# A change to a kernel

A Trainium2 kernel in raw Bass. Each change is traced through the code before it is run; then its result is given, and at the end why.

## The inputs

From the reference program:

~~~python
D_MODEL = 2048
BATCH = 1
SEQ = 256
DEPTH = 1
N_META = 16
BLOCK = 128
PAD = BLOCK - N_META
EPS = 1e-6
NEG = -1e30
FOX_HEADS = 8
FOX_HEAD_DIM = D_MODEL // 16
FOX_WIDTH = FOX_HEADS * FOX_HEAD_DIM
CONV_CH = D_MODEL // 2
CONV_K = 3
GLA_HEADS = 4
GLA_DK = D_MODEL // 16
GLA_DV = D_MODEL // 8
GLA_RANK = 16
GLA_TAU = 16.0
D_FF = D_MODEL * 11 // 4
MLP_CONV_K = 3
SPLIT_SIZES = (FOX_WIDTH, FOX_WIDTH, FOX_WIDTH, FOX_HEADS,
               CONV_CH, CONV_CH, CONV_CH,
               GLA_HEADS * GLA_DK, GLA_HEADS * GLA_DK, GLA_HEADS * GLA_DV, GLA_HEADS * GLA_DV, GLA_RANK,
               D_MODEL, D_MODEL, D_MODEL)
N_IN = sum(SPLIT_SIZES)
SPLIT_POINTS = tuple(sum(SPLIT_SIZES[:i + 1]) for i in range(len(SPLIT_SIZES) - 1))
FOX_F_START = 3 * FOX_WIDTH
kernel_name = 'hybrid_fox_shortconv_gla_block'
_drawn_inputs = setup_inputs
def setup_inputs(seed: int = 0) -> dict:
    key = jax.random.key(seed)
    ks = jax.random.split(key, 20)
    def nrm(k, shape, scale):
        return jax.random.normal(k, shape, jnp.float32) * scale
    w_in = nrm(ks[3], (DEPTH, D_MODEL, N_IN), D_MODEL ** -0.5)
    w_in = w_in.at[:, :, FOX_F_START:FOX_F_START + FOX_HEADS].multiply(0.1)
    return {
        'x': nrm(ks[0], (BATCH, SEQ, D_MODEL), 1.0),
        'meta_tokens': nrm(ks[1], (N_META, D_MODEL), 1.0),
        'norm1_g': 1.0 + nrm(ks[2], (DEPTH, D_MODEL), 0.1),
        'w_in': w_in,
        'fox_b_f': 3.0 + nrm(ks[4], (DEPTH, FOX_HEADS), 0.1),
        'gate_b': nrm(ks[5], (DEPTH, 3 * D_MODEL), 0.01),
        'conv_w': nrm(ks[6], (DEPTH, CONV_K, CONV_CH), CONV_K ** -0.5),
        'gla_w_g2': nrm(ks[7], (DEPTH, GLA_RANK, GLA_HEADS * GLA_DK), GLA_RANK ** -0.5),
        'gla_b_g': nrm(ks[8], (DEPTH, GLA_HEADS * GLA_DK), 0.1),
        'gla_norm_g': 1.0 + nrm(ks[9], (DEPTH, GLA_HEADS * GLA_DV), 0.1),
        'w_a_o': nrm(ks[10], (DEPTH, FOX_WIDTH, D_MODEL), FOX_WIDTH ** -0.5),
        'w_b_o': nrm(ks[11], (DEPTH, CONV_CH, D_MODEL), CONV_CH ** -0.5),
        'w_c_o': nrm(ks[12], (DEPTH, GLA_HEADS * GLA_DV, D_MODEL), (GLA_HEADS * GLA_DV) ** -0.5),
        'w_o': nrm(ks[13], (DEPTH, D_MODEL, D_MODEL), D_MODEL ** -0.5),
        'norm2_g': 1.0 + nrm(ks[14], (DEPTH, D_MODEL), 0.1),
        'w_up': nrm(ks[15], (DEPTH, D_MODEL, 2 * D_FF), D_MODEL ** -0.5),
        'mlp_conv_w': nrm(ks[16], (DEPTH, MLP_CONV_K, 2 * D_FF), MLP_CONV_K ** -0.5),
        'w_down': nrm(ks[17], (DEPTH, D_FF, D_MODEL), D_FF ** -0.5),
        'final_norm_g': 1.0 + nrm(ks[18], (D_MODEL,), 0.1),
    }
def setup_inputs(seed=0):
    import zlib
    import numpy as np
    out = dict(_drawn_inputs(seed))
    spreads = {}
    factors = {'fox_b_f': 50.656, 'gate_b': 24.155, 'gla_b_g': 4.522}
    for name, (base, spread) in spreads.items():
        noise = np.random.default_rng([zlib.crc32(name.encode()), seed]).standard_normal(out[name].shape)
        drawn = base * np.exp(spread * noise) if base else spread * noise
        out[name] = __import__('jax').numpy.asarray(drawn.astype(out[name].dtype))
    for name, factor in factors.items():
        out[name] = (out[name] * factor).astype(out[name].dtype)
    return out
~~~

## The kernel

This version passes the check below. Parts that the changes do not touch are left out, as marked.

~~~python
from contextlib import ExitStack
import concourse.bass as bass
from concourse import mybir
ALU = mybir.AluOpType
ACT = mybir.ActivationFunctionType
F32 = mybir.dt.float32
F32R = mybir.dt.float32r
AX_X = mybir.AxisListType.X
P = 128
EPS = 1e-6
NEG = -1e30
SLOTS = 4
LOOK = 3
KJ = 4
COLS = 256
class Phase:
    def __init__(self, prev, trips, segments):
        self.trips, self.n = trips, sum(segments)
        self.base = prev.base + prev.trips * prev.n if prev else SLOTS
        self.land0 = [prev.land0[s] + prev.trips * prev.uses[s] for s in range(SLOTS)] if prev else [0] * SLOTS
        last = min(segments[-1], prev.segments[-1]) if prev else SLOTS
# ... lines 22 to 38 left out
def hybrid_layer(nc, x, meta_tokens, norm1_g, w_in, fox_b_f, gate_b, conv_w, gla_w_g2, gla_b_g,
                 gla_norm_g, w_a_o, w_b_o, w_c_o, w_o, norm2_g, w_up, mlp_conv_w, w_down,
                 final_norm_g, out):
    _, SEQ, D = x.shape
    META = meta_tokens.shape[0]
    T = META + SEQ
    KT = D // P
    FH = fox_b_f.shape[1]
    CONV_K, CH = conv_w.shape[1:]
    FW = w_a_o.shape[1]
    RANK, GK = gla_w_g2.shape[1:]
# ... lines 50 to 52 left out
    FT = DFF // P
# ... lines 54 to 59 stand in the diff
    NSB = T // SB
# ... lines 61 to 77 left out
    GT = Phase(BR, D // COLS, [4, 4, 4, 3, 3])
# ... lines 79 to 85 stand in the diff
    DN_SET = tuple(UP_SET[s] + UP.trips for s in range(2))
    with ExitStack() as ctx:
        def sem(name):
            return ctx.enter_context(nc.semaphore(name))
        keep = ExitStack()
        def sb(name, shape, dt=F32, scope=None):
# ... lines 92 to 99 stand in the diff
        hT = sb("hT", [P, KT, T])
        par = sb("par", [P, 3 * KT + 3 * KT + 8 + GH])
        cvw = sb("cvw", [P, CONV_K, CH // P])
# ... lines 103 to 108 stand in the diff
        newt = sb("newt", [P, T])
        rinv = newt
        rstd = sb("rstd", [P, T])
# ... lines 112 to 119 stand in the diff
        xl = sb("xl", [P, KT, T], F32R, xn_scope)
        narrow = ExitStack()
# ... lines 122 to 127 stand in the diff
        bo_l = sb("bo_l", [P, 3, BKT, NQ], F32R, br_out)
        tmp = ExitStack()
# ... lines 130 to 133 left out
        tmp.close()
        brt = ExitStack()
# ... lines 136 to 143 stand in the diff
        fk = sb("fk", [P, 2, T], F32, brt)
        fq = sb("fq", [P, 2, T], F32, brt)
        gqk = sb("gqk", [P, 2, T], F32, brt)
        gv = sb("gv", [P, 2, T], F32, brt)
        cneg = sb("cneg", [FH, 2, T], F32, brt)
        vtok = sb("vtok", [P, 2, 2, P], F32, brt)
        vtok0 = sb("vtok0", [META, 2, P], F32, brt)
# ... lines 151 to 158 stand in the diff
        kdtok = sb("kdtok", [P, P], F32, brt)
        kdtok0 = sb("kdtok0", [META, P], F32, brt)
        gvt = sb("gvt", [P, 2, DV], F32, brt)
# ... lines 162 to 170 left out
        kh = sb("kh", [P, 2, 7, P], F32, early)
        early.close()
# ... lines 173 to 179 stand in the diff
        pro = ExitStack()
# ... lines 181 to 205 left out
        sq3 = sb("sq3", [P, 2, SEQ])
# ... lines 207 to 210 left out
        set_free = [sem("set0_free"), sem("set1_free")]
# ... lines 212 to 214 left out
        narrow_in, narrow_hi, narrow_lo = sem("narrow_in"), sem("narrow_hi"), sem("narrow_lo")
# ... lines 216 to 218 left out
        const_set = sem("const_set")
# ... lines 220 to 227 left out
        b_ready = sem("b_ready")
        c_ready, ctok_ps, ctok_copied = sem("c_ready"), sem("ctok_ps"), sem("ctok_copied")
        bh_ready, eb_ready = sem("bh_ready"), sem("eb_ready")
        tri_sub, off_sub, tri_exp, off_exp = sem("tri_sub"), sem("off_sub"), sem("tri_exp"), sem("off_exp")
        kd_ready, off_ready, tri_ready, qe_ready = sem("kd_ready"), sem("off_ready"), sem("tri_ready"), sem("qe_ready")
        kd_ps, kdtok_ready, gv_ps, gvt_ready = sem("kd_ps"), sem("kdtok_ready"), sem("gv_ps"), sem("gvt_ready")
        off_ps, tri_ps, st0_ps, st1_ps = sem("off_ps"), sem("tri_ps"), sem("st0_ps"), sem("st1_ps")
        st0_ready, st1_ready, att_ready, go_ps, go_copied = (sem(n) for n in ("st0_ready", "st1_ready", "att_ready", "go_ps", "go_copied"))
# ... lines 236 to 248 stand in the diff
            return buf[:, s, j * COLS + n * P:j * COLS + (n + 1) * P]
# ... lines 250 to 261 left out
        def _(sp):
# ... lines 263 to 280 left out
            def load(ph, i, q, w, k0, col):
# ... lines 282 to 286 left out
                kts = KJ // parts
# ... lines 288 to 312 left out
            with sp.Fori(0, UP.trips) as i:
                for q in range(8):
                    load(UP, i, q, w_up[0], (q % 4) * KJ, i * COLS + (q // 4) * DFF)
# ... lines 316 to 324 stand in the diff
        @block.gpsimd
        def _(pool):
            nc.gpsimd.memset(ident[:], 0.0).then_inc(const_set, 1)
            pool.wait_ge(const_set, 1)
            nc.gpsimd.affine_select(out=ident[:], in_=ident[:], compare_op=ALU.not_equal, fill=1.0, base=0,
                                    pattern=[[-1, P]], channel_multiplier=1).then_inc(const_set, 1)
            nc.gpsimd.memset(nw[:], 0.0).then_inc(narrow_zero, 1)
            nc.gpsimd.memset(ones[:], 1.0).then_inc(const_set, 1)
# ... lines 333 to 337 left out
            pool.wait_ge(rs1_ready, 1)
# ... lines 339 to 346 stand in the diff
                                    pattern=[[0, META]], channel_multiplier=-1).then_inc(const_set, 1)
# ... lines 348 to 354 stand in the diff
        def _(act):
            def round_panel(ph, i, q):
                s = ph.slot(q)
                act.wait_ge(landed[s], ph.landed(i, q))
                act.wait_ge(panel_used, ph.before(i, q))
                nc.scalar.copy(hi[:, s, :], raw[:, s, :]).then_inc(hi_ready, 1)
            def pair_done(ph, i, q):
                act.wait_ge(panel_used, ph.panel(i, q) + 1)
            act.sem_inc(hi_ready, SLOTS)
            act.wait_ge(g1_ps, 1)
            nc.scalar.copy(g1[:], ps[:, 2, 0:KT]).then_inc(g1_ok, 1)
            act.wait_ge(g1_ok, 1)
            for pair in range(KT // 2):
# ... lines 368 to 371 left out
                nc.scalar.activation(sq1[:, buf], hT[:, 2 * pair:2 * pair + 2, :], ACT.Square).then_inc(xt_squared, 1)
# ... lines 373 to 379 stand in the diff
                round_panel(BR, 0, q)
            act.wait_ge(par_t, 1)
            nc.scalar.copy(par[:, KT:], ps[:, 2, KT:NPAR]).then_inc(par_ok, 1)
            nc.scalar.copy(cvw[:].rearrange("p k a -> p (k a)"), ps[:, 2, P:P + CONV_K * CH // P]).then_inc(par_ok, 1)
            nc.scalar.copy(mcw[:].rearrange("p k a -> p (k a)"), ps[:, 3, 0:CONV_K * 2 * FT]).then_inc(set_free[1], 1)
            act.wait_ge(stat_inv, 1)
            nc.scalar.activation(rstd[:], rinv[:], ACT.Sqrt).then_inc(stat_root, 1)
# ... lines 387 to 403 left out
            with act.Fori(0, BR.trips) as i:
                for q in range(BR.n):
# ... lines 406 to 415 left out
                    if q == 4:
                        act.wait_ge(off_sub, i + 1)
                        nc.scalar.activation(kd[:], kd[:], ACT.Exp, scale=-1.0)
                        for u in range(1, 8):
                            keys = kh[:, :, u - 1, 0:SB * u]
# ... lines 421 to 440 left out
                    if q == 17:
                        act.wait_ge(vt_ps, i + 1)
                        nc.scalar.copy(vtok[:].rearrange("p c h d -> p (c h d)"), AUX[2])
                        nc.scalar.copy(vtok0[:].rearrange("p h d -> p (h d)"), AUX[1][0:META, 0:2 * P]).then_inc(vtok_ready, 1)
                    if q == 18:
                        act.wait_ge(gstat_inv, i + 1)
                        nc.scalar.activation(rstd[:, 0:NQ], rinv[:, 0:NQ], ACT.Sqrt).then_inc(gstat_root, 1)
# ... lines 448 to 458 stand in the diff
                    if q == 25:
                        act.wait_ge(r_neg, i + 1)
                        nc.scalar.activation(sil[:], sil[:], ACT.Exp).then_inc(r_exp, 1)
                    if q in (26, 28):
                        h = (q - 26) // 2
                        act.wait_ge(pt_ps, i * 2 + (h + 1))
# ... lines 465 to 471 stand in the diff
                    if q == 30:
# ... lines 473 to 480 stand in the diff
                    if q in (3, 7, 11):
                        g = q // 4
                        act.wait_ge(set_free[g % 2], i * 3 + (GT_SET[g % 2] + (1 + g // 2)))
# ... lines 484 to 517 left out
            def down_trip(i, last):
                for q in range(DN.n):
                    if not (last and q + LOOK >= DN.n):
                        round_panel(DN, i, q + LOOK)
                    if q % 11 == 10:
                        pair = q // 11
                        act.wait_ge(set_free[pair], i + (DN_SET[pair] + 1))
                        nc.scalar.activation(sq3[:], h3[:], ACT.Square).then_inc(h3_squared, 1)
                        for n in range(2):
# ... lines 527 to 532 stand in the diff
            act.wait_ge(fst_inv, 1)
            nc.scalar.activation(tokst[:, 2, :], tokst[:, 1, :], ACT.Sqrt).then_inc(fst_root, 1)
        @block.vector
        def _(dve):
            chain = [0, 0, 0]
            def link(ins):
                chain[2] += 1
                ins.then_inc(vec, 1)
            def linked(i):
                dve.wait_ge(vec, i * chain[1] + (chain[0] + chain[2]))
            def trip(per):
                chain[1], chain[2] = per, 0
            def trips_done(trips):
                assert chain[1] == chain[2], chain
                chain[0] += trips * chain[1]
                chain[1] = chain[2] = 0
# ... lines 549 to 558 left out
            def root_step(i, n):
# ... lines 560 to 566 left out
                linked(i)
            def evacuate(dst, ph, i, q, st, n, a=0):
# ... lines 569 to 574 stand in the diff
                dve.wait_ge(xg_hi, pair + 1)
# ... lines 576 to 579 left out
            for pair in range(KT // 2):
                dve.wait_ge(xt_ps, pair + 1)
                at = 4 + 2 * (pair % 2)
# ... lines 583 to 590 stand in the diff
            link(nc.vector.tensor_scalar(var[:], ps[:, 1, 0:T], 1.0 / D, EPS, ALU.mult, ALU.add))
            linked(0)
# ... lines 593 to 628 left out
            nc.vector.tensor_tensor_scan(crow[:], fmin, flog, 0.0, ALU.add, ALU.subtract).then_inc(c_ready, 1)
            dve.wait_ge(z_log, 2)
# ... lines 631 to 650 stand in the diff
                                                          ALU.subtract)
# ... lines 652 to 713 left out
                    if q in (21, 22):
                        h = q - 21
                        S = AUX[1 + 2 * h]
                        dve.wait_ge(score_ps, i * 2 + (h + 1))
                        dve.wait_ge(ctok_copied, i + 1)
                        c1, c2 = ctok[:, 0, bass.ds(i * 2 + h, 1)], ctok[:, 1, bass.ds(i * 2 + h, 1)]
                        nc.vector.scalar_tensor_tensor(out=sc[:, h, META + P:T], in0=S[:, META + P:T], scalar=c2, in1=causal[:],
                                                       op0=ALU.add, op1=ALU.add)
                        nc.vector.tensor_scalar(sc[:, h, 0:META + P], S[:, 0:META + P], c2, None, ALU.add)
# ... lines 723 to 733 stand in the diff
                        for h in range(2):
# ... lines 735 to 741 stand in the diff
                        dve.wait_ge(set_free[1], i * BR_PER[1] + (BR_SET[1] + 3))
                        nc.vector.tensor_scalar(sil[:], gr, -1.0, 80.0, ALU.mult, ALU.min).then_inc(r_neg, 1)
                    if q == 26:
                        dve.wait_ge(r_exp, i + 1)
# ... lines 746 to 750 left out
                        nc.vector.tensor_tensor(sil[:], sil[:], on, ALU.mult).then_inc(oc_full, 1)
                    if q == 28:
                        dve.wait_ge(oc_hi, i + 1)
                        nc.vector.tensor_tensor(bo_l[:, 2, bass.ds(i * 2, 2), :], sil[:],
                                                bo_h[:, 2, bass.ds(i * 2, 2), :].bitcast(F32), ALU.subtract)
# ... lines 756 to 762 stand in the diff
                        link(nc.vector.tensor_tensor(cc, cc, ch, ALU.mult))
# ... lines 764 to 778 left out
                    if q == 3:
                        pair_done(BR, i, q)
                        nc.vector.tensor_tensor(gqk[:, 1, :], ps[:, 1, 0:T], rs1[:], ALU.mult)
                        nc.vector.scalar_tensor_tensor(out=gqk[:, 0, :], in0=ps[:, 0, 0:T], scalar=float(P) ** -0.5, in1=rs1[:],
# ... lines 783 to 790 stand in the diff
                                     27: (cc, C0, NC), 31: (ch, C0, NC)}[q]
# ... lines 792 to 798 stand in the diff
                trips_done(BR.trips)
# ... lines 800 to 831 left out
            with dve.Fori(0, WO.trips) as i:
                for q in range(WO.n):
                    split_panel(WO, i, q + LOOK)
                    if q % 4 == 3:
                        pair = q // 4
                        at = bass.ds(i * 4 + 2 * pair, 2)
# ... lines 838 to 850 left out
            def up_trip(i, first):
# ... lines 852 to 858 stand in the diff
                        nc.vector.reciprocal(rinv[:, 0:NQ], var[:, 0:NQ]).then_inc(r2_inv, 1)
                    if first and q == 2:
                        dve.wait_ge(r2_root, 1)
                        nc.vector.tensor_tensor(newt[:, 0:NQ], rstd[:, 0:NQ], rstd[:, 0:NQ], ALU.mult).then_inc(r2_step, 1)
# ... lines 863 to 902 left out
            def copy_rows(pair, i, count):
                dve.wait_ge(yt_ps, count)
# ... lines 905 to 911 stand in the diff
                    if q == 4 and not first:
                        copy_rows(1, i - 1, i * 2)
                    if q == 15:
                        copy_rows(0, i, i * 2 + 1)
                    if q % 11 == 10:
                        pair = q // 11
# ... lines 918 to 940 stand in the diff
            link(nc.vector.scalar_tensor_tensor(out=tokst[:, 3, :], in0=tokst[:, 3, :], scalar=-0.5, in1=tokst[:, 0, :],
                                                op0=ALU.mult, op1=ALU.mult))
            linked(0)
# ... lines 944 to 967 stand in the diff
            pe.sem_inc(panel_used, SLOTS)
            def use_narrow(c):
                pe.wait_ge(xg_lo, 2 * (c + 1))
                pe.wait_ge(narrow_lo, 1)
# ... lines 972 to 1048 left out
            def gla_output(i):
# ... lines 1050 to 1052 left out
                for e in range(2):
# ... lines 1054 to 1056 left out
                    for c in range(2):
                        tok = slice(META + c * P, META + (c + 1) * P)
                        nc.tensor.matmul(o[:, tok], gvt[:, c, cols], att[:, tok], start=True, stop=False)
                        ins = nc.tensor.matmul(o[:, tok], state[:, c, cols], qe[:, tok], start=False, stop=True)
                ins.then_inc(go_ps, 1)
# ... lines 1062 to 1079 stand in the diff
                    pe.wait_ge(ctok_copied, i + 1)
                else:
                    pe.wait_ge(pt_copied, i * 2 + 1)
                t1 = T
                nc.tensor.transpose(AUX[0][:, 0:P], sc[:, h, META + P:T], ident[:])
                nc.tensor.transpose(AUX[0][:, P:2 * P], sc[:, h, META:META + P], ident[:])
# ... lines 1086 to 1093 stand in the diff
                nc.tensor.matmul(o[:, META + P:T], vtok[:, 1, h, :], pt[:, 0:P], start=True, stop=False)
                nc.tensor.matmul(o[:, META + P:T], vtok[:, 0, h, :], pt[:, P:2 * P], start=False, stop=False)
# ... lines 1096 to 1109 stand in the diff
                    if q == 14:
                        gla_output(i)
                    if q == 16:
# ... lines 1113 to 1116 left out
                        pe.wait_ge(set_free[0], i * BR_PER[0] + (BR_SET[0] + 2))
# ... lines 1118 to 1132 left out
            with pe.Fori(0, GT.trips) as i:
                for q in range(GT.n):
                    if q < 12:
                        g, kq = q // 4, q % 4
                        st, before = g % 2, g // 2
                        mv = x_window(kq * KJ, Q0, NQ)
                        last = 3
                    else:
                        g, kq = (q - 12) // 2, q % 2
                        st, before = (g + 1) % 2, 1 + (g + 1) // 2
                        mv = (lambda g, k0: lambda j: (bo_h[:, g, k0 + j, :], bo_l[:, g, k0 + j, :]))(g, kq * KJ)
                        last = 1
# ... lines 1145 to 1149 left out
            with pe.Fori(0, WO.trips) as i:
                for q in range(WO.n):
                    st, kq = q // 4, q % 4
# ... lines 1153 to 1157 left out
            def up_trip(i, first):
                for q in range(UP.n):
                    st, kq = q // 4, q % 4
                    if kq == 0:
                        pe.wait_ge(set_free[st], i + UP_SET[st])
# ... lines 1163 to 1169 stand in the diff
            with pe.Fori(1, UP.trips) as i:
                up_trip(i, False)
            def transpose_rows(pair, count):
                pe.wait_ge(h3_scaled, count)
                if not isinstance(count, int) or count > 1:
                    pe.wait_ge(yt_copied, count - 1)
# ... lines 1176 to 1180 left out
            def down_trip(i, first):
                for q in range(DN.n):
                    st, kq = q // 11, q % 11
# ... lines 1184 to 1193 left out
            down_trip(0, True)
# ... lines 1195 to 1203 stand in the diff
        'w_a_o', 'w_b_o', 'w_c_o', 'w_o', 'norm2_g', 'w_up', 'mlp_conv_w', 'w_down', 'final_norm_g']
# ... lines 1205 to 1219 left out
~~~

## The check

Each version is built for the chip and then run in the instruction-level simulator with its race detector on. The run must end, and the outputs must be finite and agree with the reference within bounds. A version can fail by a data race, a semaphore race, a deadlock, NaN or inf, wrong values, a read of memory that it has not written, or a refusal by the build. The simulator fills memory that was never written with NaN and refuses most reads of bytes that still belong to an earlier tile.

## Change 1, to the kernel above

~~~diff
--- before.py
+++ after.py
@@ -54,6 +54,7 @@
     BKT = FW // P
     Q0 = META - (CONV_K - 1)
     NQ = T - Q0
+    QM = META - Q0
     C0 = Q0 - (CONV_K - 1)
     NC = T - C0
     SB = 16
@@ -79,7 +80,7 @@
     WO = Phase(GT, D // COLS // 2, [4, 4])
     UP = Phase(WO, DFF // COLS, [4, 4])
     DN = Phase(UP, D // COLS // 2, [4, 4, 3, 4, 4, 3])
-    BR_SET, BR_PER = (1, 1), (5, 4)
+    BR_SET, BR_PER = (1, 1), (4, 4)
     GT_SET = tuple(BR_SET[s] + BR.trips * BR_PER[s] for s in range(2))
     WO_SET = tuple(GT_SET[s] + GT.trips * 3 for s in range(2))
     UP_SET = tuple(WO_SET[s] + WO.trips for s in range(2))
@@ -92,8 +93,8 @@
             return (scope or keep).enter_context(nc.sbuf_tensor(name, shape, dt))
         ps = ctx.enter_context(nc.psum_tensor("ps", [P, 8, 512], F32))
         AUX = [ps[:, 4 + b, :] for b in range(4)]
-        def pset(s, n, rows=P):
-            return ps[0:rows, 2 * s:2 * s + 2, 0:n]
+        def pset(s, n):
+            return ps[:, 4:7:2, 0:n] if s == 2 else ps[:, 2 * s:2 * s + 2, 0:n]
         raw = sb("raw", [P, SLOTS, KJ * COLS])
         hi = sb("hi", [P, SLOTS, KJ * COLS], F32R)
         lo = sb("lo", [P, SLOTS, KJ * COLS], F32R)
@@ -103,6 +104,7 @@
         mcw = sb("mcw", [P, CONV_K, 2 * FT])
         N1, N2, NF, GB, GN, BG = 0, KT, 2 * KT, 3 * KT, 6 * KT, 6 * KT + 8
         NPAR = BG + GH
+        ones_r = sb("ones_r", [32 + FH, P], F32R)
         ident = sb("ident", [P, P])
         ones = sb("ones", [P, P])
         var = sb("var", [P, T])
@@ -112,8 +114,8 @@
         rs1 = sb("rs1", [P, T])
         sqsum = rs1
         g1 = sb("g1", [P, KT])
+        warm = sb("warm", [P, 1])
         tokst = sb("tokst", [P, 4, 2])
-        wg2 = sb("wg2", [RANK, GK])
         bf = sb("bf", [FH, 1])
         xn_scope = ExitStack()
         xh = sb("xh", [P, KT, T], F32R, xn_scope)
@@ -122,6 +124,7 @@
         nw = sb("nw", [P, KT * SM_N + P - SM_N], F32, narrow)
         nw_h = sb("nw_h", [P, KT * SM_N + P - SM_N], F32R, narrow)
         nw_l = sb("nw_l", [P, KT * SM_N + P - SM_N], F32R, narrow)
+        wg2 = sb("wg2", [RANK, GK], F32, narrow)
         narrow.close()
         br_out = ExitStack()
         bo_h = sb("bo_h", [P, 3, BKT, NQ], F32R, br_out)
@@ -136,8 +139,9 @@
         ball = sb("ball", [P, GH, T], F32, brt)
         crow = sb("crow", [FH, T], F32, brt)
         ctok = sb("ctok", [P, 2, FH], F32, brt)
-        ctok0 = sb("ctok0", [META, FH], F32, brt)
+        ctok0 = sb("ctok0", [QM, FH], F32, brt)
         causal = sb("causal", [P, P], F32, brt)
+        causal0 = sb("causal0", [QM, META], F32, brt)
         blockd = sb("blockd", [P, T], F32, brt)
         every = sb("every", [P, P + SB], F32, brt)
         fv = sb("fv", [P, 2, T], F32, brt)
@@ -151,8 +155,11 @@
         nmax = sb("nmax", [P, 2, 3], F32, brt)
         psum_row = sb("psum_row", [P, 2, 3], F32, brt)
         pinv = sb("pinv", [P, 2, 3], F32, brt)
-        bh = sb("bh", [P, T], F32, brt)
-        eb = sb("eb", [P, T], F32, brt)
+        gates = ExitStack()
+        bh = sb("bh", [P, T], F32, gates)
+        eb = sb("eb", [P, T], F32, gates)
+        gates.close()
+        cst = sb("cst", [32 + FH, 2, T], F32R, brt)
         qh = sb("qh", [P, 2, 7, SB], F32, brt)
         kd = sb("kd", [P, META + P], F32, brt)
         qe = sb("qe", [P, T], F32, brt)
@@ -173,7 +180,7 @@
         late = ExitStack()
         sc = sb("sc", [P, 2, 432], F32, late)
         pt = sb("pt", [P, 384], F32, late)
-        pt0 = sb("pt0", [META, T], F32, late)
+        pt0 = sb("pt0", [META, 2 * P + QM], F32, late)
         osq = sb("osq", [P, 2, NQ], F32, late)
         sil = osq
         late.close()
@@ -236,13 +243,13 @@
         gstat_ps, gstat_inv, gstat_root = sem("gstat_ps"), sem("gstat_inv"), sem("gstat_root")
         cneg_ready, vt_ps, vtok_ready, score_ps = sem("cneg_ready"), sem("vt_ps"), sem("vtok_ready"), sem("score_ps")
         smax_ready, p_exp, p_ready, pt_ps, pt_copied, pv_ps = (sem(n) for n in ("smax_ready", "p_exp", "p_ready", "pt_ps", "pt_copied", "pv_ps"))
-        r_neg, r_exp, oc_full, oc_hi, oa_hi, ob_hi, bo_lo = (sem(n) for n in ("r_neg", "r_exp", "oc_full", "oc_hi", "oa_hi", "ob_hi", "bo_lo"))
+        r_neg, r_exp, oc_full, oc_hi, oa_hi, oa_lo, ob_full, ob_hi, bo_lo = (sem(n) for n in ("r_neg", "r_exp", "oc_full", "oc_hi", "oa_hi", "oa_lo", "ob_full", "ob_hi", "bo_lo"))
         mix_full, mix_hi, mix_lo = sem("mix_full"), sem("mix_hi"), sem("mix_lo")
         h2_hi, h2_lo, h2_squared, h2sq_sum = (sem(n) for n in ("h2_hi", "h2_lo", "h2_squared", "h2sq_sum"))
         r2_ps, r2_step, r2_inv, r2_root = sem("r2_ps"), sem("r2_step"), sem("r2_inv"), sem("r2_root")
         gate_conv, gate_silu, act_full, act_hi, act_lo = (sem(n) for n in ("gate_conv", "gate_silu", "act_full", "act_hi_ok", "act_lo_ok"))
         h3_scaled, h3_squared, yt_ps, yt_copied = (sem(n) for n in ("h3_scaled", "h3_squared", "yt_ps", "yt_copied"))
-        fst_sum, fst_ps, fst_inv, fst_root, y_scaled, y_out = (sem(n) for n in ("fst_sum", "fst_ps", "fst_inv", "fst_root", "y_scaled", "y_out"))
+        fst_ps, fst_inv, fst_root, y_scaled, y_out = (sem(n) for n in ("fst_ps", "fst_inv", "fst_root", "y_scaled", "y_out"))
         def panel(buf, s):
             return buf[:, s, :].rearrange("p (j n) -> p j n", j=KJ)
         def tiles(buf, s, j, n):
@@ -316,9 +323,9 @@
             with sp.Fori(0, DN.trips) as i:
                 for q in range(22):
                     load(DN, i, q, w_down[0], (q % 11) * KJ, i * (2 * COLS) + (q // 11) * COLS)
-            for b in range(2):
-                for h in range(2):
-                    sp.wait_ge(y_scaled, 2 * b + h + 1)
+            for h in range(2):
+                for b in range(2):
+                    sp.wait_ge(y_scaled, 2 * h + b + 1)
                     sp.dma_start(out[0, b * P:(b + 1) * P, h * (D // 2):(h + 1) * (D // 2)],
                                  ybuf[:, b, h * (D // 2):(h + 1) * (D // 2)]).then_inc(y_out, 16)
             sp.wait_ge(y_out, 64)
@@ -339,8 +346,11 @@
             pool.wait_ge(set_free[1], 1)
             nc.gpsimd.memset(kh[:], 0.0).then_inc(kh_zero, 1)
             nc.gpsimd.memset(causal[:], 0.0).then_inc(const_set, 1)
+            nc.gpsimd.memset(causal0[:], 0.0).then_inc(const_set, 1)
             nc.gpsimd.memset(blockd[:], 1.0).then_inc(const_set, 1)
-            pool.wait_ge(const_set, 5)
+            pool.wait_ge(const_set, 6)
+            nc.gpsimd.affine_select(out=causal0[:], in_=causal0[:], compare_op=ALU.is_ge, fill=NEG, base=Q0,
+                                    pattern=[[-1, META]], channel_multiplier=1).then_inc(const_set, 1)
             nc.gpsimd.affine_select(out=causal[:], in_=causal[:], compare_op=ALU.is_ge, fill=NEG, base=0,
                                     pattern=[[-1, P]], channel_multiplier=1).then_inc(const_set, 1)
             nc.gpsimd.affine_select(out=blockd[:, 0:META], in_=blockd[:, 0:META], compare_op=ALU.is_ge, fill=0.0, base=SB - 1,
@@ -348,7 +358,7 @@
             bd = chunk_subs(blockd[:])
             nc.gpsimd.affine_select(out=bd, in_=bd, compare_op=ALU.is_ge, fill=0.0, base=0,
                                     pattern=[[0, 2], [-SB, 8], [0, SB]], channel_multiplier=1).then_inc(const_set, 1)
-            pool.wait_ge(const_set, 8)
+            pool.wait_ge(const_set, 10)
             nc.gpsimd.affine_select(out=bd, in_=bd, compare_op=ALU.is_ge, fill=0.0, base=SB - 1,
                                     pattern=[[0, 2], [SB, 8], [0, SB]], channel_multiplier=-1).then_inc(const_set, 1)
         @block.scalar
@@ -373,7 +383,7 @@
                 for kt in (2 * pair, 2 * pair + 1):
                     ins = nc.scalar.activation(xh[:, kt, :], hT[:, kt, :], ACT.Copy, scale=g1[:, kt:kt + 1])
                 ins.then_inc(xg_hi, 1)
-                if pair == 4:
+                if pair == 3:
                     act.wait_ge(narrow_in, 32)
                     nc.scalar.copy(nw_h[:], nw[:]).then_inc(narrow_hi, 1)
             for q in range(LOOK):
@@ -448,11 +458,11 @@
                     if q == 21:
                         act.wait_ge(ctok_ps, i + 1)
                         nc.scalar.copy(ctok[:].rearrange("p b h -> p (b h)"), AUX[2][:, 0:2 * FH])
-                        nc.scalar.copy(ctok0[:], AUX[2][0:META, 2 * FH:3 * FH]).then_inc(ctok_copied, 1)
+                        nc.scalar.copy(ctok0[:], AUX[2][0:QM, 2 * FH:3 * FH]).then_inc(ctok_copied, 1)
                     if q in (22, 23):
                         h = q - 22
                         act.wait_ge(smax_ready, i * 2 + (h + 1))
-                        for rows, a, b, t in ((P, 0, T, 0), (P, T, T + META + P, 1), (META, T + META + P, 432, 2)):
+                        for rows, a, b, t in ((P, 0, T, 0), (P, T, T + META + P, 1), (QM, T + META + P, 432, 2)):
                             ins = nc.scalar.activation(sc[0:rows, h, a:b], sc[0:rows, h, a:b], ACT.Exp,
                                                        bias=nmax[0:rows, h, t:t + 1], accum_out=psum_row[0:rows, h, t:t + 1])
                         ins.then_inc(p_exp, 1)
@@ -465,7 +475,7 @@
                         if h:
                             act.wait_ge(pv_ps, i * 2 + 1)
                         nc.scalar.copy(pt[:], AUX[0][:, 0:384])
-                        nc.scalar.copy(pt0[:], AUX[2][0:META, 0:T]).then_inc(pt_copied, 1)
+                        nc.scalar.copy(pt0[:], AUX[2][0:META, 0:2 * P + QM]).then_inc(pt_copied, 1)
                     if q == 27:
                         act.wait_ge(oc_full, i + 1)
                         nc.scalar.copy(bo_h[:, 2, bass.ds(i * 2, 2), :], sil[:]).then_inc(oc_hi, 1)
@@ -473,8 +483,9 @@
                         act.wait_ge(pv_ps, i * 2 + 2)
                         nc.scalar.copy(bo_h[:, 0, bass.ds(i * 2, 2), :], ps[:, 5:8:2, Q0:T]).then_inc(oa_hi, 1)
                     if q == BR.n - 1:
-                        act.wait_ge(set_free[0], i * BR_PER[0] + (BR_SET[0] + 5))
+                        act.wait_ge(ob_full, i + 1)
                         nc.scalar.copy(bo_h[:, 1, bass.ds(i * 2, 2), :], cy).then_inc(ob_hi, 1)
+            nc.scalar.activation(warm[:], ones[:, 0:1], ACT.Sigmoid)
             with act.Fori(0, GT.trips) as i:
                 for q in range(GT.n):
                     round_panel(GT, i, q + LOOK)
@@ -527,6 +538,7 @@
                             ins = nc.scalar.activation(hg[:, n, :], h3[:, n, :], ACT.Copy,
                                                        scale=par[:, bass.ds(i * 4 + (NF + 2 * pair + n), 1)])
                         ins.then_inc(h3_scaled, 1)
+            nc.scalar.activation(warm[:], ones[:, 0:1], ACT.Sqrt)
             with act.Fori(0, DN.trips - 1) as i:
                 down_trip(i, False)
             down_trip(DN.trips - 1, True)
@@ -569,6 +581,7 @@
                 pair_done(ph, i, q)
                 r = rs1[:, a:a + n].unsqueeze(1).broadcast_to([P, 2, n])
                 nc.vector.tensor_tensor(dst, pset(st, n), r, ALU.mult).then_inc(set_free[st], 1)
+            nc.vector.memset(ones_r[:].bitcast(F32), 1.0)
             dve.sem_inc(lo_ready, SLOTS)
             trip(0)
             def split_input(pair):
@@ -583,8 +596,9 @@
                 nc.vector.tensor_copy(hT[:, 2 * pair:2 * pair + 2, :], ps[:, at:at + 2, 0:T]).then_inc(xt_copied, 1)
                 if pair >= 3:
                     split_input(pair - 3)
-            dve.wait_ge(narrow_hi, 1)
-            nc.vector.tensor_tensor(nw_l[:], nw[:], nw_h[:].bitcast(F32), ALU.subtract).then_inc(narrow_lo, 1)
+                if pair == 6:
+                    dve.wait_ge(narrow_hi, 1)
+                    nc.vector.tensor_tensor(nw_l[:], nw[:], nw_h[:].bitcast(F32), ALU.subtract).then_inc(narrow_lo, 1)
             split_input(5)
             split_input(6)
             dve.wait_ge(stat_ps, 1)
@@ -631,20 +645,28 @@
             for g in range(1, GH):
                 sum_gates(g)
             dve.wait_ge(c_ready, 1)
-            dve.wait_ge(const_set, 9)
+            dve.wait_ge(const_set, 11)
             dve.wait_ge(b_ready, GH)
             dve.wait_ge(kh_zero, 1)
             straight_done()
             with dve.Fori(0, BR.trips) as i:
-                trip(19)
+                trip(22)
                 for q in range(BR.n):
                     split_panel(BR, i, q + LOOK)
                     bs, q16, k16 = subs(bh[:]), subs(gqk[:, 0, :]), subs(gqk[:, 1, :])
                     if q == 0:
+                        dve.wait_ge(bh_ready, i + 1)
+                    if q == 14:
+                        dve.wait_ge(st1_ready, i + 1)
+                        link(nc.vector.memset(cst[:].bitcast(F32), 0.0))
                         for h in range(2):
-                            nc.vector.tensor_scalar(cneg[:, h, :], crow[:], ident[0:FH, bass.ds(i * 2 + h, 1)], -1.0,
-                                                    ALU.mult, ALU.mult).then_inc(cneg_ready, 1)
-                        dve.wait_ge(bh_ready, i + 1)
+                            ins = nc.vector.tensor_scalar(cneg[:, h, :], crow[:], ident[0:FH, bass.ds(i * 2 + h, 1)], -1.0,
+                                                          ALU.mult, ALU.mult)
+                        link(ins)
+                        linked(i)
+                        link(nc.vector.tensor_copy(cst[0:FH], cneg[:]))
+                        linked(i)
+                        nc.vector.tensor_tensor(cst[32:32 + FH], cneg[:], cst[0:FH].bitcast(F32), ALU.subtract).then_inc(cneg_ready, 1)
                     if q < 3:
                         for r in ((0, 1, 2, 3), (4, 5, 6, 7, 8), tuple(range(9, SB)))[q]:
                             ins = nc.vector.tensor_tensor(tri_r(r), bs[:, :, r:SB], bs[:, :, r:r + 1].broadcast_to([P, NSB, SB - r]),
@@ -723,11 +745,11 @@
                         nc.vector.scalar_tensor_tensor(out=sc[:, h, T + META:T + META + P], in0=S[:, T + META:T + META + P], scalar=c1,
                                                        in1=causal[:], op0=ALU.add, op1=ALU.add)
                         nc.vector.tensor_scalar(sc[:, h, T:T + META], S[:, T:T + META], c1, None, ALU.add)
-                        link(nc.vector.scalar_tensor_tensor(out=sc[0:META, h, T + META + P:432], in0=S[0:META, T + META + P:432],
-                                                            scalar=ctok0[:, bass.ds(i * 2 + h, 1)], in1=causal[0:META, 0:META],
+                        link(nc.vector.scalar_tensor_tensor(out=sc[0:QM, h, T + META + P:432], in0=S[0:QM, T + META + P:432],
+                                                            scalar=ctok0[:, bass.ds(i * 2 + h, 1)], in1=causal0[:],
                                                             op0=ALU.add, op1=ALU.add))
                         linked(i)
-                        for rows, a, b, t in ((P, 0, T, 0), (P, T, T + META + P, 1), (META, T + META + P, 432, 2)):
+                        for rows, a, b, t in ((P, 0, T, 0), (P, T, T + META + P, 1), (QM, T + META + P, 432, 2)):
                             ins = nc.vector.tensor_reduce(nmax[0:rows, h, t:t + 1], sc[0:rows, h, a:b], AX_X, ALU.max, negate=True)
                         ins.then_inc(smax_ready, 1)
                     if q == 24:
@@ -735,7 +757,7 @@
                             dve.wait_ge(p_exp, i * 2 + (h + 1))
                             link(nc.vector.reciprocal(pinv[:, h, :], psum_row[:, h, :]))
                             linked(i)
-                            for rows, a, b, t in ((P, 0, T, 0), (P, T, T + META + P, 1), (META, T + META + P, 432, 2)):
+                            for rows, a, b, t in ((P, 0, T, 0), (P, T, T + META + P, 1), (QM, T + META + P, 432, 2)):
                                 ins = nc.vector.tensor_scalar(sc[0:rows, h, a:b], sc[0:rows, h, a:b], pinv[0:rows, h, t:t + 1],
                                                               None, ALU.mult)
                             ins.then_inc(p_ready, 1)
@@ -756,7 +778,7 @@
                     if q == 30:
                         dve.wait_ge(oa_hi, i + 1)
                         nc.vector.tensor_tensor(bo_l[:, 0, bass.ds(i * 2, 2), :], ps[:, 5:8:2, Q0:T],
-                                                bo_h[:, 0, bass.ds(i * 2, 2), :].bitcast(F32), ALU.subtract)
+                                                bo_h[:, 0, bass.ds(i * 2, 2), :].bitcast(F32), ALU.subtract).then_inc(oa_lo, 1)
                     if q == 32:
                         dve.wait_ge(set_free[1], i * BR_PER[1] + (BR_SET[1] + 4))
                         dve.wait_ge(set_free[0], i * BR_PER[0] + (BR_SET[0] + 4))
@@ -783,8 +805,8 @@
                                                        op0=ALU.mult, op1=ALU.mult).then_inc(set_free[0], 1)
                     if q == 19:
                         pair_done(BR, i, q)
-                        nc.vector.scalar_tensor_tensor(out=fq[:], in0=pset(0, T), scalar=float(P) ** -0.5,
-                                                       in1=rs1[:].unsqueeze(1).broadcast_to([P, 2, T]),
+                        nc.vector.scalar_tensor_tensor(out=fq[:, :, Q0:T], in0=pset(0, NQ), scalar=float(P) ** -0.5,
+                                                       in1=rs1[:, Q0:T].unsqueeze(1).broadcast_to([P, 2, NQ]),
                                                        op0=ALU.mult, op1=ALU.mult).then_inc(set_free[0], 1)
                     if q in (7, 11, 15, 23, 27, 31):
                         dst, a, n = {7: (gv[:], 0, T), 11: (fv[:], 0, T), 15: (fk[:], 0, T), 23: (gr, Q0, NQ),
@@ -792,7 +814,7 @@
                         evacuate(dst, BR, i, q, (q // 4) % 2, n, a)
                     if q == BR.n - 1:
                         pair_done(BR, i, q)
-                        nc.vector.tensor_tensor(cy, cy, pset(0, NQ), ALU.mult).then_inc(set_free[0], 1)
+                        nc.vector.tensor_tensor(cy, cy, pset(2, NQ), ALU.mult).then_inc(ob_full, 1)
                         dve.wait_ge(ob_hi, i + 1)
                         nc.vector.tensor_tensor(bo_l[:, 1, bass.ds(i * 2, 2), :], cy,
                                                 bo_h[:, 1, bass.ds(i * 2, 2), :].bitcast(F32), ALU.subtract).then_inc(bo_lo, 1)
@@ -852,7 +874,7 @@
                 trip(5)
                 for q in range(UP.n):
                     split_panel(UP, i, q + LOOK)
-                    if first and q == 0:
+                    if first and q == 1:
                         dve.wait_ge(r2_ps, 1)
                         nc.vector.tensor_scalar(var[:, 0:NQ], AUX[0][:, 0:NQ], 1.0 / D, EPS, ALU.mult, ALU.add).then_inc(r2_step, 1)
                         dve.wait_ge(r2_step, 1)
@@ -905,7 +927,7 @@
                 nc.vector.tensor_copy(ybuf[:, :, bass.ds(i * (2 * COLS) + pair * COLS, COLS)],
                                       AUX[pair].rearrange("p (b n) -> p b n", b=2)).then_inc(yt_copied, 1)
             def down_trip(i, first, last):
-                trip(4)
+                trip(2 if last else 4)
                 for q in range(DN.n):
                     if not (last and q + LOOK >= DN.n):
                         split_panel(DN, i, q + LOOK)
@@ -918,23 +940,22 @@
                         pair_done(DN, i, q)
                         nc.vector.tensor_tensor(h3[:], hT[:, bass.ds(i * 4 + 2 * pair, 2), META:T], pset(pair, SEQ),
                                                 ALU.add).then_inc(set_free[pair], 1)
+                        if last and pair:
+                            break
                         dve.wait_ge(h3_squared, i * 2 + (pair + 1))
                         for n in range(2):
                             link(nc.vector.tensor_tensor(sqsum[:, 0:SEQ], sqsum[:, 0:SEQ], sq3[:, n, :], ALU.add))
-                            linked(i)
+                            linked(0 if last else i)
             down_trip(0, True, False)
             with dve.Fori(1, DN.trips - 1) as i:
                 down_trip(i, False, False)
+            trips_done(DN.trips - 1)
             down_trip(DN.trips - 1, False, True)
-            trips_done(DN.trips)
-            link(nc.vector.memset(tokst[:], 0.0))
-            nc.vector.tensor_copy(newt[:, 0:1], sqsum[:, 0:1]).then_inc(fst_sum, 1)
+            trips_done(1)
             dve.wait_ge(fst_ps, 1)
-            linked(0)
             link(nc.vector.tensor_scalar(tokst[:, 0, :], AUX[2][:, 0:2], 1.0 / D, EPS, ALU.mult, ALU.add))
             linked(0)
             nc.vector.reciprocal(tokst[:, 1, :], tokst[:, 0, :]).then_inc(fst_inv, 1)
-            copy_rows(1, DN.trips - 1, 2 * DN.trips)
             dve.wait_ge(fst_root, 1)
             link(nc.vector.tensor_tensor(tokst[:, 3, :], tokst[:, 2, :], tokst[:, 2, :], ALU.mult))
             linked(0)
@@ -944,24 +965,27 @@
             link(nc.vector.scalar_tensor_tensor(out=tokst[:, 2, :], in0=tokst[:, 3, :], scalar=1.5, in1=tokst[:, 2, :],
                                                 op0=ALU.add, op1=ALU.mult))
             linked(0)
-            dve.wait_ge(yt_copied, 2 * DN.trips)
-            for b in range(2):
-                for h in range(2):
+            dve.wait_ge(yt_copied, 2 * DN.trips - 1)
+            for h in range(2):
+                if h:
+                    copy_rows(1, DN.trips - 1, 2 * DN.trips)
+                    dve.wait_ge(yt_copied, 2 * DN.trips)
+                for b in range(2):
                     quarter = ybuf[:, b, h * (D // 2):(h + 1) * (D // 2)]
                     nc.vector.tensor_scalar(quarter, quarter, tokst[:, 2, b:b + 1], None, ALU.mult).then_inc(y_scaled, 1)
         @block.tensor
         def _(pe):
-            def use_panel(ph, i, q, st, moving, n, first, last, kts=KJ):
+            def use_panel(ph, i, q, st, moving, n, first, last):
                 pe.wait_ge(lo_ready, ph.panel(i, q) + 1)
                 s = ph.slot(q)
                 for m in range(2):
-                    acc = ps[:, 2 * st + m, 0:n]
-                    for j in range(kts):
+                    acc = pset(st, n)[:, m, :]
+                    for j in range(KJ):
                         mh, ml = moving(j)
                         w_hi, w_lo = tiles(hi, s, j, m), tiles(lo, s, j, m)
                         nc.tensor.matmul(acc, w_hi, mh, start=first and j == 0, stop=False)
                         nc.tensor.matmul(acc, w_hi, ml, start=False, stop=False)
-                        ins = nc.tensor.matmul(acc, w_lo, mh, start=False, stop=last and j == kts - 1)
+                        ins = nc.tensor.matmul(acc, w_lo, mh, start=False, stop=last and j == KJ - 1)
                 ins.then_inc(panel_used, 1)
             def x_window(kt0, a, n):
                 return lambda j: (xh[:, kt0 + j, a:a + n], xl[:, kt0 + j, a:a + n])
@@ -1062,18 +1086,21 @@
             def fox_scores(i):
                 pe.wait_ge(set_free[0], i * BR_PER[0] + (BR_SET[0] + 3))
                 pe.wait_ge(set_free[1], i * BR_PER[1] + (BR_SET[1] + 2))
-                pe.wait_ge(cneg_ready, i * 2 + 2)
+                pe.wait_ge(cneg_ready, i + 1)
                 pe.wait_ge(vtok_ready, i + 1)
                 for h in range(2):
                     S = AUX[1 + 2 * h]
-                    for rows, at, q_at, keys in ((P, 0, META + P, T), (P, T, META, META + P), (META, T + META + P, 0, META)):
-                        nc.tensor.matmul(S[0:rows, at:at + keys], fq[:, h, q_at:q_at + rows], fk[:, h, 0:keys], start=True, stop=False)
-                        ins = nc.tensor.matmul(S[0:rows, at:at + keys], ones[0:FH, 0:rows], cneg[:, h, 0:keys], start=False, stop=True)
-                    ins.then_inc(score_ps, 1)
+                    for at, q_at, keys in ((0, META + P, T), (T, META, META + P)):
+                        nc.tensor.matmul(S[:, at:at + keys], fq[:, h, q_at:q_at + P], fk[:, h, 0:keys], start=True, stop=False)
+                        nc.tensor.matmul(S[:, at:at + keys], ones_r[:], cst[:, h, 0:keys], start=False, stop=True)
+                    at = T + META + P
+                    nc.tensor.matmul(S[0:QM, at:at + META], fq[:, h, Q0:META], fk[:, h, 0:META], start=True, stop=False)
+                    nc.tensor.matmul(S[0:QM, at:at + META], ones[0:FH, 0:QM], cneg[:, h, 0:META], start=False,
+                                     stop=True).then_inc(score_ps, 1)
                 for c in range(2):
                     nc.tensor.transpose(AUX[2][:, c * FH:(c + 1) * FH], crow[:, META + c * P:META + (c + 1) * P],
                                         ident[0:FH, 0:FH])
-                nc.tensor.transpose(AUX[2][0:META, 2 * FH:3 * FH], crow[:, 0:META], ident[0:FH, 0:FH]).then_inc(ctok_ps, 1)
+                nc.tensor.transpose(AUX[2][0:QM, 2 * FH:3 * FH], crow[:, Q0:META], ident[0:FH, 0:FH]).then_inc(ctok_ps, 1)
             def fox_transposes(i, h):
                 pe.wait_ge(p_ready, i * 2 + (h + 1))
                 if h == 0:
@@ -1086,8 +1113,8 @@
                 nc.tensor.transpose(AUX[0][:, 2 * P:3 * P], sc[:, h, t1 + META:t1 + META + P], ident[:])
                 nc.tensor.transpose(AUX[2][0:META, 0:P], sc[:, h, 0:META], ident[:])
                 nc.tensor.transpose(AUX[2][0:META, P:2 * P], sc[:, h, t1:t1 + META], ident[:])
-                nc.tensor.transpose(AUX[2][0:META, 2 * P:2 * P + META], sc[0:META, h, t1 + META + P:t1 + 2 * META + P],
-                                    ident[0:META, 0:META]).then_inc(pt_ps, 1)
+                nc.tensor.transpose(AUX[2][0:META, 2 * P:2 * P + QM], sc[0:QM, h, t1 + META + P:t1 + 2 * META + P],
+                                    ident[0:QM, 0:QM]).then_inc(pt_ps, 1)
             def fox_output(i, h):
                 pe.wait_ge(pt_copied, i * 2 + (h + 1))
                 o = AUX[1 + 2 * h]
@@ -1096,14 +1123,16 @@
                 nc.tensor.matmul(o[:, META + P:T], vtok0[:, h, :], pt0[:, 0:P], start=False, stop=True)
                 nc.tensor.matmul(o[:, META:META + P], vtok[:, 0, h, :], pt[:, 2 * P:3 * P], start=True, stop=False)
                 nc.tensor.matmul(o[:, META:META + P], vtok0[:, h, :], pt0[:, P:2 * P], start=False, stop=True)
-                nc.tensor.matmul(o[:, 0:META], vtok0[:, h, :], pt0[:, 2 * P:2 * P + META], start=True, stop=True).then_inc(pv_ps, 1)
-            window = [(0, T)] * 5 + [(Q0, NQ), (C0, NC), (C0, NC), (Q0, NQ)]
+                nc.tensor.matmul(o[:, Q0:META], vtok0[:, h, :], pt0[:, 2 * P:2 * P + QM], start=True, stop=True).then_inc(pv_ps, 1)
+            window = [(0, T)] * 4 + [(Q0, NQ), (Q0, NQ), (C0, NC), (C0, NC), (Q0, NQ)]
             with pe.Fori(0, BR.trips) as i:
                 for q in range(BR.n):
                     pair = q // 4
-                    st = pair % 2
-                    if q % 4 == 0:
+                    st = pair % 2 if pair < 8 else 2
+                    if q % 4 == 0 and pair < 8:
                         pe.wait_ge(set_free[st], i * BR_PER[st] + (BR_SET[st] + pair // 2))
+                    if q == 32:
+                        pe.wait_ge(oa_lo, i + 1)
                     a, n = window[pair]
                     use_panel(BR, i, q, st, x_window((q % 4) * KJ, a, n), n, q % 4 == 0, q % 4 == 3)
                     gla_state_parts(i, q)
@@ -1163,7 +1192,7 @@
                     if first:
                         pe.wait_ge(h2_lo, 2 * kq + 2)
                     use_panel(UP, i, q, st, x_window(kq * KJ, 0, NQ), NQ, kq == 0, kq == 3)
-                    if first and q == 0:
+                    if first and q == 1:
                         pe.wait_ge(h2sq_sum, KT)
                         nc.tensor.matmul(AUX[0][:, 0:NQ], ones[:], sqsum[:, 0:NQ], start=True, stop=True).then_inc(r2_ps, 1)
             up_trip(0, True)
@@ -1195,9 +1224,12 @@
             with pe.Fori(1, DN.trips - 1) as i:
                 down_trip(i, False)
             down_trip(DN.trips - 1, False)
-            pe.wait_ge(fst_sum, 1)
+            pe.wait_ge(h3_squared, 2 * DN.trips)
             for b in range(2):
-                ins = nc.tensor.matmul(AUX[2][:, b:b + 1], sqsum[:, b * P:(b + 1) * P], ones[:, 0:1], start=True, stop=True)
+                tok = slice(b * P, (b + 1) * P)
+                nc.tensor.matmul(AUX[2][:, b:b + 1], sqsum[:, tok], ones[:, 0:1], start=True, stop=False)
+                for n in range(2):
+                    ins = nc.tensor.matmul(AUX[2][:, b:b + 1], sq3[:, n, tok], ones[:, 0:1], start=False, stop=n == 1)
             ins.then_inc(fst_ps, 1)
             transpose_rows(1, 2 * DN.trips)
 _INS = ['x', 'meta_tokens', 'norm1_g', 'w_in', 'fox_b_f', 'gate_b', 'conv_w', 'gla_w_g2', 'gla_b_g', 'gla_norm_g',
~~~

### Trace

1. Hunks in order.
- QM = META − Q0 = 16 − 14 = 2; BR_PER becomes (4, 4).
- `pset(2, n)` is banks 4 and 6.
- New `ones_r` (40 partitions), `warm`, `causal0`, `cst`; `wg2` moves into `narrow`; `ctok0`, `pt0` shrink; `cst` takes the bytes of `bh`, `eb`.
- New semaphores `oa_lo`, `ob_full`; `fst_sum` goes.
- Output DMA order; `const_set` totals; the narrow split earlier; QM rows in softmax; two table-warming activations.
- DVE q 14 builds `cst`; links 19 to 22; pair 4 on window Q0; pair 8 on banks 4 and 6; the UP statistic at q 1; the down tail regrouped; PE side to match.

2. Set counters. Set 0 starts at 1 and is raised at q = 3, 11, 19, 27, four per trip now that pair 8 raises `ob_full`. Trip 0: pair 0 waits 1, pair 2 waits 2, pair 4 waits 3, pair 6 waits 4, `fox_scores` waits 1 + 3 = 4 (q 19), DVE q 32 waits 5 (q 27). Trip 1 adds 4 to each. `GT_SET` follows from BR_PER. The totals agree.

3. Can pair 8 overwrite banks 4 and 6 while they are in use? PE waits `oa_lo` at q 32. `oa_lo` comes from DVE q 30, after `oa_hi`, after ACT's `pv_ps` wait for both heads, after `pt_copied` for both; that last copy reads AUX[0] and AUX[2]. The printed readers are finished. Does the wait form a cycle? DVE q 30 needs panel 33 rounded, whose slot is freed by panel 29. The position of `fox_output(i, 1)` on PE is in lines left out; ACT q 30 already waits on it, and nothing printed places it past q 32.

4. Can the next trip write banks 4 or 6 before DVE reads pair 8? The set-0 wait no longer covers this. `use_panel` for q = 3 of trip i+1 waits for the split issued at DVE q 0 of that trip, which follows the `ob_hi` wait, itself after `ob_full`. A write to AUX in q 0..2 would need another wait; those lines are left out, though the named GLA products (`kd`, states, `gv` at q 7) need DVE work of the same trip. After the final trip the next printed AUX use is in UP, behind many such splits.

5. `cst` over `bh` and `eb`: 2·272·4 = 2176 bytes against 2·1088 = 2176, so nothing else is covered. DVE waits `st1_ready` before the memset. That this closes every reader of `eb` depends on lines left out; printed uses of `bh` are at q < 3. Next, could trip i+1 write `bh` while PE still reads `cst`? ACT at q 22, 23 waits `smax_ready`, which follows `score_ps`, so ACT's next trip is ordered behind PE. The memset every trip also removes remnants of `bh` from rows 8..31.

6. The DVE chain at q 14: memset link, second `tensor_scalar` link, copy link: three, and 19 + 3 = 22. `linked(i)` stands before the copy and before the subtraction. The subtraction has both inputs at partition 0 and its output at partition 32, so it is outside the two-quadrant input hazard in the Trainium skill's VectorE page. `cneg_ready` is raised once, and PE waits i + 1. Rows 0..7 are the rounded half, 32..39 the remainder, 8..31 zero; times ones they sum to the old product.

7. Are the float32r operands legal? `ones_r` and `cst` are memset through `bitcast(F32)` with 1.0 and 0.0, then read as F32R. These values need no rounding; the Trainium skill does not say that a builder demands a rounding producer. It remains a risk. Keys of 272 and 144, K = 40, and one bank are in range.

8. QM rows. Scores occupy columns 416..432 of two partitions. `causal0` keeps p − j + 14 ≥ 0, and row p is position 14 + p: right. The transpose gives 16 by 2 into columns 256..257; `pt0` is 258 wide; the output goes to o[:, 14:16], and DVE and ACT read from Q0 = 14. `fq` is written from Q0 on, and reads begin at Q0. `reciprocal` reads all 128 rows of `psum_row` slot 2, of which ACT now writes 2 instead of 16. Rows above 15 were already unwritten by ACT, so initial contents must come from a left-out line, and an instruction for rows 16 up alone would start off a quadrant. A whole-tile fill is the likely source; it is unseen.

9. `const_set`: ident 1, select 2, ones 3, causal 4, causal0 5, blockd 6, wait 6; four selects make 10, wait 10; last 11, DVE waits 11. Complete.

10. `wg2` (2048 bytes) lies after three 3392-byte narrow tiles, ending at 12224, inside `bo_h` at 24768. The first printed write of `bo_h` is at BR q 27, after the gates are built (`b_ready`). The narrow split: ACT pair 3 raises `narrow_hi` after its own `xg_hi`; DVE pair 6 waits after `split_input(3)`, which needs only `xg_hi` 4. No cycle.

11. UP statistic at q 1: PE runs panel 1, then `r2_ps`; DVE q 1 splits panel 4 first. If ACT waited on `r2_inv` at q 0, panel 4 would never be rounded. That ACT line is left out. DVE asks for `r2_root` at q 2, which fits an ACT wait at q 1 after rounding panel 4.

12. Down tail, DN.trips = 4. Trips 0..2 carry four links each, 12; the last carries two, with `linked(0)` on top of 12. The break is at q 21, the final q. PE waits `h3_squared` 8: that Square follows `set_free[1]`, raised by DVE after the pair-0 sums, so both `sqsum` and `sq3` are settled. Columns b = 0, 1 are consecutive closed groups in bank 6. All four `tokst` rows are written before being read, so the removed memset is not missed.

13. Output: `yt_copied` 7 covers columns 0..1023; for h = 1 the last copy gives 8. DVE order and SP's `2 * h + b + 1` coincide. `transpose_rows(1, 8)` needs `yt_copied` 7, from q 15. The `warm` activations read `ones`, ordered through earlier waits.

14. Weighing: no printed line shows a fault. The riskiest new access is pair 8 on banks 4 and 6, closed by `pe.wait_ge(oa_lo, i + 1)` before and by the split order after. Next come the `cst` overlay and the UP q 1 move, both leaning on lines left out. The forecast is a pass.

Verdict before the run: it passes the check (chance of passing: 73 in 100).

### Result

The version passed the check.

## Why change 1 passed

A near version read memory that it had not written, or went out of bounds:

~~~text
RuntimeError: Attempt to read data for sbuf tensor kh (id: 67) accessed memory that's potentially conflicting with
  - osq (line 93, 
~~~

From that version to this one (the hunks that bear on the fault; 3 others are left out):

~~~diff
--- before.py
+++ after.py
@@ -156,6 +156,9 @@
         psum_row = sb("psum_row", [P, 2, 3], F32, brt)
         pinv = sb("pinv", [P, 2, 3], F32, brt)
-        bh = sb("bh", [P, T], F32, brt)
-        eb = sb("eb", [P, T], F32, brt)
+        gates = ExitStack()
+        bh = sb("bh", [P, T], F32, gates)
+        eb = sb("eb", [P, T], F32, gates)
+        gates.close()
+        cst = sb("cst", [32 + FH, 2, T], F32R, brt)
         qh = sb("qh", [P, 2, 7, SB], F32, brt)
         kd = sb("kd", [P, META + P], F32, brt)
@@ -179,5 +182,4 @@
         pt = sb("pt", [P, 384], F32, late)
         pt0 = sb("pt0", [META, 2 * P + QM], F32, late)
-        cst = sb("cst", [32 + FH, 2, T], F32R, late)
         osq = sb("osq", [P, 2, NQ], F32, late)
         sil = osq
@@ -656,4 +658,5 @@
                         dve.wait_ge(bh_ready, i + 1)
                     if q == 14:
+                        dve.wait_ge(st1_ready, i + 1)
                         link(nc.vector.memset(cst[:].bitcast(F32), 0.0))
                         for h in range(2):
~~~

The easiest place to break was the home of `cst`. `sb("cst", [32 + FH, 2, T], F32R, brt)` takes 2·272·4 = 2176 bytes, exactly the two 1088-byte rows of `bh` and `eb` closed by `gates.close()`, so later offsets stay put. `dve.wait_ge(st1_ready, i + 1)` orders the memset behind the state products.

The near version put `cst` in `late`, before `osq`. There `sc`, `pt` and `pt0` take 3456 + 1536 + 1032 = 6024 bytes, so `osq` lay at offsets of about 8,200 to 10,300; the passing version has it at about 6,050 to 8,100. The message names a read of `kh` against `osq`, so the shift put `osq` on bytes of `kh`. The base of `early` is left out; that `early` and `late` start together is likely.

`kh` must outlive a trip. Pool clears it once, `nc.gpsimd.memset(kh[:], 0.0)`, and the keys are written only up to `SB * u`. The columns above still hold the first zeros, so `sil` written there would be read in the next trip. The rule, from the message: most reads may not touch bytes that another tile has taken and that their own tile has not written since.

In the kernel before the change, `osq` ended at 8144 with the wider `pt0`; the 56-byte shrink moves its end down to about 8,100.

The trace in hindsight. Step 5 decided the part the near run bears on: it found 2176 bytes against 2·1088, which is why nothing else is covered, and quoted the `st1_ready` wait. It never asked about `osq` and `kh`, or that zeros in `kh` must last across trips, so the risk the near version met was closed only by the byte count. Steps 3, 4, 5, 8, 10 and 11 leaned on left-out lines. The pass settles for the simulator the float32r memsets of step 7, the initial rows of `psum_row` in step 8 and the UP order of step 11; the chip is not run.

To carry over. When a tile is added to or moved between overlaid scopes, add up the offsets of the tiles behind it, and check them against any overlaid tile that is cleared once and read in every trip.
